# A change to a kernel

A Trainium2 kernel in raw Bass. Each change is traced through the code before it is run; then its result is given, and at the end why.

## The inputs

From the reference program:

~~~python
D_MODEL = 1024
BATCH = 1
SEQ = 256
DEPTH = 2
DEC_BATCH = 1
DEC_SEQ = 256
PAST_LEN = 128
PLE_DIM = 256
N_MIXERS = 2
N_MLA_LAYERS = (DEPTH + 1) // 2
N_GDN_LAYERS = DEPTH // 2
MLA_HEADS = 8
MLA_NOPE_DIM = 128
MLA_ROPE_DIM = 64
MLA_V_DIM = 128
MLA_Q_LORA = 256
MLA_KV_LORA = 128
MLA_IN_DIM = MLA_Q_LORA + MLA_KV_LORA + MLA_ROPE_DIM
ROPE_THETA = 10000.0
Q_BLOCK = 128
GDN_HEADS = 8
GDN_DK = 128
GDN_DV = 128
GDN_CONV = 5
GDN_CHUNK = 64
GDN_QKV_DIM = 2 * GDN_HEADS * GDN_DK + GDN_HEADS * GDN_DV
GDN_IN_DIM = GDN_QKV_DIM + GDN_HEADS * GDN_DV + 4 * GDN_HEADS
N_EXPERTS = 16
D_EXPERT = 1024
EC_CAPACITY_FACTOR = 2
NORM_EPS = 1e-6
kernel_name = 'hybrid_mla_gdn_ec_encoder'
~~~

The reference program's inputs, by name, type and shape:

~~~text
x_prompt: float32 [1, 256, 1024]
x_sample: float32 [1, 256, 1024]
p_prompt: float32 [2, 1, 256, 256]
p_sample: float32 [2, 1, 256, 256]
norm_mix_g: float32 [2, 1024]
norm_ffn_g: float32 [2, 1024]
norm_ple_g: float32 [2, 1024]
final_norm_g: float32 [1024]
mla_w_in: float32 [1, 1024, 448]
mla_q_norm_g: float32 [1, 256]
mla_w_qb: float32 [1, 256, 1536]
mla_kv_norm_g: float32 [1, 128]
mla_w_kvb: float32 [1, 128, 2048]
mla_w_out: float32 [1, 1024, 1024]
gdn_w_in: float32 [1, 1024, 4128]
gdn_conv_w: float32 [1, 5, 3072]
gdn_A_log: float32 [1, 2, 8]
gdn_dt_bias: float32 [1, 2, 8]
gdn_norm_g: float32 [1, 128]
gdn_w_out: float32 [1, 1024, 1024]
moe_w_router: float32 [2, 1024, 16]
moe_w_gate: float32 [2, 16, 1024, 1024]
moe_w_up: float32 [2, 16, 1024, 1024]
moe_w_down: float32 [2, 16, 1024, 1024]
ple_w_proj: float32 [2, 256, 1024]
ple_w_gate: float32 [2, 1024, 1024]
~~~

## The kernel

This version passes the check below. Parts that the changes do not touch are left out, as marked.

~~~python
from contextlib import ExitStack
import numpy as np
import concourse.bass as bass
from concourse import mybir
P = 128
F32 = mybir.dt.float32
U32 = mybir.dt.uint32
ALU = mybir.AluOpType
ACT = mybir.ActivationFunctionType
AX_X = mybir.AxisListType.X
D = 1024
KD = D // P
NS = 2
SEQ = 256
T = NS * SEQ
NJ = T // P
NT = SEQ // P
# ... lines 18 to 24 left out
NE = 16
FE = 1024
CAP = 2 * SEQ // NE
NSLOT = 8
SLOTW = 4096
HALF = 512
GRP = 4
NQ = NE // GRP
NTOK = NS * CAP
# ... lines 34 to 42 left out
GH = 8
# ... lines 44 to 50 left out
    def __init__(self, sem, name, n, readers, before=None):
# ... lines 52 to 65 left out
        before = [x for x in range(i % len(self.readers)) if self.readers[x] == r]
# ... lines 67 to 76 left out
        self.order, self.first, self.banks = [], first, banks
# ... lines 78 to 88 left out
def trunk_kernel(nc, x_prompt, x_sample, p_prompt, p_sample, norm_mix_g, norm_ffn_g, norm_ple_g,
# ... lines 90 to 93 left out
    with ExitStack() as ctx:
# ... lines 95 to 101 left out
        xn = sb("xn", [P, NJ, D])
        xt = sb("xt", [P, KD, T])
        work = sb("work", [P, D])
        ident = sb("ident", [P, P])
        ones = sb("ones", [P, P])
        diag32 = sb("diag32", [P, 32])
        token = sb("token", [P, NT])
        gains = sb("gains", [P, 64])
        ffn_gains = sb("ffn_gains", [P, 4, 4])
# ... lines 111 to 118 left out
        cs = sb("cs", [P, 2, NT, ROPE // 2])
# ... lines 120 to 128 left out
        psum = ctx.enter_context(nc.psum_tensor("banks", [P, NBANK, HALF], F32))
# ... lines 130 to 142 left out
        w_mo = [slot(3, HEADS, HALF), slot(4, HEADS, HALF)]
# ... lines 144 to 147 left out
        qrr = xt[:, 4:8, :].rearrange("p k t -> p (k t)").rearrange("p (j w) -> p j w", j=NJ)
        ot = xt[:, :, :]
        rows = misc[0:64, 5632:5760]
        oh = xt[:, 0:4, :]
        sc = xt[:, 4:8, :].rearrange("p q (j t) -> p q j t", j=NJ)
# ... lines 153 to 158 stand in the diff
        soft = work[:, 640:704].rearrange("p (j e) -> p j e", j=NJ)
        topv = sb("topv", [32, CAP])
        topi = sb("topi", [32, CAP], U32)
        topf = sb("topf", [32, CAP])
        gcol = sb("gcol", [P, NQ, NS])
        spread = hid_t[0:32, :, :, :].rearrange("p a b w -> p (a b w)").rearrange("p (a c) -> p a c", c=CAP)
# ... lines 165 to 178 left out
        pad = misc[:, 0:1040].rearrange("p (b s w) -> p b s w", b=2, s=NS)
        cacc = misc[:, 1040:2064].rearrange("p (b s w) -> p b s w", b=2, s=NS)
# ... lines 181 to 188 left out
        flat_xn = xn[:, :, :].rearrange("p j d -> p (j d)")
# ... lines 190 to 198 left out
        o_acc = xn[:, :, :].rearrange("p j (h w) -> p j h w", h=GH)
        gw_out = [slot(2, KD, HALF), xt[:, :, :]]
        got = misc[:, 0:4096].rearrange("p (h t) -> p h t", h=HEADS)
        fg = misc[:, 5120:6144]
        banks = Ring()
# ... lines 204 to 228 left out
        def lane(q, a):
            d, s, m = a // 2, a % 2, q % 2
            n = m if d == 0 else 1 - m
            return d, s, n, NT * s + n
# ... lines 233 to 291 left out
        def user_before(m):
            return max(x for x in range(m) if slot_of(0, x) == slot_of(0, m))
        def last_user(r):
            return max(x for x in range(NPIECE) if slot_of(0, x) == place(0, r))
        def nth_load(l, m):
            return sum(slot_of(l, x) == slot_of(l, m) for x in range(m + 1))
# ... lines 298 to 304 stand in the diff
        lay = []
        for l in range(2):
            L = Layer()
            lay.append(L)
            L.no = l
            prev = lay[0] if l else None
# ... lines 311 to 345 left out
            L.s_xt = stage("ffn_xt", KD, AV, before=s_xt1 if l else s_xt0)
            L.s_lg = stage("router", 1, ["dve"], before=prev and prev.s_ib)
            L.s_lgt = stage("router_t", 1, ["dve"], before=L.s_lg)
            L.s_at = stage("aff_t", 1, ["dve"], before=L.s_lgt)
            L.s_gt = stage("top_t", 1, ["dve"], before=L.s_at)
# ... lines 351 to 356 stand in the diff
        x_in = [sem(f"x_in{j}") for j in range(NJ)]
        consts, ident_done = sem("consts"), sem("ident_done")
        act_link, dve_link, pool_link = sem("act_link"), sem("dve_link"), sem("pool_link")
        sq_done, rstd_done, xn_act, xn_dve = sem("sq_done"), sem("rstd_done"), sem("xn_act"), sem("xn_dve")
        lat_sq, lat_rstd = sem("lat_squares"), sem("lat_rstd")
# ... lines 362 to 380 left out
        use = {}
# ... lines 382 to 406 left out
        def _(sp):
            for j in range(NJ):
                x = (x_prompt, x_sample)[j // NT]
                sp.dma_start(h[:, j, :], x[0, (j % NT) * P:(j % NT + 1) * P, :]).then_inc(x_in[j], 16)
# ... lines 411 to 414 left out
            for f in range(2):
                sp.dma_start(w_mo[f], wo[:, :, f * HALF:(f + 1) * HALF]).then_inc(loaded[3 + f], 16)
            def load_piece(l, m):
                if m < 4:
                    kind, n = ("gate", "up")[m // 2], 0
                elif m >= NPIECE - 2:
# ... lines 421 to 430 left out
                elif m == EXTRA + 1:
                    sp.dma_start(slot(slot_n, 4, D)[:, 2:4, :], src[:, kh, 2:4, :]).then_inc(loaded[slot_n], 16)
                elif m == NPIECE - 1:
# ... lines 434 to 437 left out
            for l in LAYERS:
                if l == 1:
# ... lines 440 to 442 left out
                    for u in range(8):
# ... lines 444 to 446 left out
                        sp.dma_start(slot(6 + u % 2, KD, HALF), wi[:, :, u * HALF:(u + 1) * HALF]).then_inc(loaded[6 + u % 2], 16)
                    wo = gdn_w_out[0].rearrange("(k p) n -> p k n", p=P)
                    sp.wait_ge(*core["d"].full(16))
                    sp.dma_start(gw_out[1], wo[:, :, HALF:D]).then_inc(gdn_out1_in, 16)
                    sp.wait_ge(*core["z6"].full(QS))
                    sp.dma_start(gw_out[0], wo[:, :, 0:HALF]).then_inc(loaded[2], 16)
# ... lines 453 to 471 left out
                for m in range(EXTRA + 1, NPIECE):
                    if m == NARROW + 7:
# ... lines 474 to 476 left out
                        for s, x in enumerate((p_prompt, p_sample)):
                            sp.dma_start(pin(l)[:, NT * s:NT * s + NT, :],
# ... lines 479 to 482 left out
                for f in range(2):
                    sp.wait_ge(moe_sem["w_used"], last_user(4 + f) + 1 + L.done["w_used"])
                    n = ple_slot(l, 2 + f)
                    sp.dma_start(slot(n, KD, HALF), wg[:, :, f * HALF:(f + 1) * HALF]).then_inc(loaded[n], 16)
                if l == 1:
                    sp.wait_ge(moe_sem["scat_in_psum"], 8 * NQ + L.done["scat_in_psum"])
                    sp.dma_start(fg, final_norm_g.partition_broadcast(P)).then_inc(fg_in, 16)
            for j in range(NJ):
                y = (y_prompt, y_sample)[j // NT]
                sp.wait_ge(out_ready, j + 1)
                sp.dma_start(y[0, (j % NT) * P:(j % NT + 1) * P, :], xn[:, j, :]).then_inc(out_done, 16)
            sp.wait_ge(out_done, 16 * NJ)
        @block.gpsimd
        def _(pool):
# ... lines 497 to 502 left out
            link(pool.memset(ident[:, :], 0.0))
            link(pool.affine_select(out=ident[:, :], in_=ident[:, :], compare_op=ALU.not_equal, fill=1.0,
# ... lines 505 to 514 left out
            link(pool.iota(token[:, :], pattern=[[P, NT]], base=0, channel_multiplier=1,
# ... lines 516 to 529 left out
            pool.dma_start(ffn_gains[:, :, :], norm_ffn_g.rearrange("l (a p k) -> p (l a) k", a=2, k=4)).then_inc(tab_in, 16)
            pool.dma_start(alog[:, 0, :], gdn_A_log.rearrange("l d h -> (l d h)").partition_broadcast(P)).then_inc(alog_in, 16)
            pool.dma_start(alog[:, 1, :], gdn_dt_bias.rearrange("l d h -> (l d h)").partition_broadcast(P)).then_inc(alog_in, 16)
            def gdn_pool():
# ... lines 534 to 536 left out
                def decay_terms(q):
# ... lines 538 to 540 left out
                    for a in range(4):
                        d, s, n, j = lane(q, a)
                        g = fac[:, F_G, j, 8 * d + 4 * f:8 * d + 4 * f + 4].unsqueeze(2).to_broadcast([P, 4, P])
# ... lines 544 to 584 left out
        def half(j, f, name):
            dst, src = xn[:, j, f * HALF:(f + 1) * HALF], h[:, j, f * HALF:(f + 1) * HALF]
# ... lines 587 to 589 left out
        def added(eng, name, j, f):
# ... lines 591 to 596 left out
            elif prev in ("ffn0", "ffn1"):
                eng.wait_ge(moe_sem["scat_free"], 8 * NQ * int(prev[3]) + 8 * (NQ - 1) + 2 * j + f + 1)
            else:
                eng.wait_ge(ple_added, 2 * NJ * int(prev[3]) + 2 * j + f + 1)
        def norm_act(act, name, j):
            i = norm_no[name]
            for f in range(2):
# ... lines 604 to 606 left out
                act.activation(junk, h[:, j, f * HALF:(f + 1) * HALF], ACT.Square, scale=1.0 / 32, accum_out=s).then_inc(sq_done, 1)
# ... lines 608 to 612 left out
            if name not in ("mix0", "last"):
                act.wait_ge(rstd_done, NJ * i + j + 1)
                dst, src = half(j, 0, name)
                act.activation(dst, src, ACT.Copy, scale=rstd[:, j:j + 1]).then_inc(xn_act, 1)
# ... lines 617 to 620 left out
        def xt_out(eng, which, st, row, from_=None):
            for k in range(KD):
# ... lines 623 to 625 left out
                src, dst, g = psum[:, banks.bank(st, k), :], xt[:, k, :], (from_ or gain)(row + k)
# ... lines 627 to 632 left out
        def _(act):
# ... lines 634 to 640 left out
            def copy_out(st, i, dst, cols=HALF, banks=banks):
                act.wait_ge(*st.full(i + 1))
                act.activation(dst, psum[:, banks.bank(st, i), 0:cols], ACT.Copy).then_inc(st.freed(i)[0], 1)
# ... lines 644 to 692 left out
            def gdn_act():
# ... lines 694 to 709 left out
                for c in range(25):
                    if c < 24:
# ... lines 712 to 716 left out
                        act.activation(pad[:, c % 2, :, 2:258],
                                       psum[:, banks.bank(s_qkv, c), :].rearrange("p (s w) -> p s w", s=NS), ACT.Copy).then_inc(s_qkv.freed(c)[0], 1)
# ... lines 719 to 736 left out
                def values_in(i):
                    act.wait_ge(*s_vt.full(i + 1))
                    for j in range(NJ):
                        ins = act.activation(vnat[:, j, i, :], psum[:, natural_banks.bank(s_vt, i), j * P:(j + 1) * P], ACT.Copy,
# ... lines 741 to 755 left out
                def start_level(q):
                    if q >= 2:
                        act.wait_ge(*core["dt5"].full(q - 1))
                    act.activation(c_u1[q % 2], diag32[:, :].unsqueeze(1).to_broadcast([P, 16, 32]), ACT.Copy).then_inc(u1_init, 1)
# ... lines 760 to 762 left out
                    for g in range(4):
                        gs = slice(32 * g, 32 * g + 32)
                        ins = act.activation(c_mc[gs, :, :], c_m[q % 2][gs, :, gs], ACT.Copy)
                    ins.then_inc(mc_done, 1)
                def spread_u(q, v):
# ... lines 768 to 770 left out
                    for h_ in range(4):
                        hs = slice(32 * h_, 32 * h_ + 32)
                        ins = act.activation(c_ux[min(q, 1)][hs, :, :, hs], src[hs, :, :, :], ACT.Copy)
                    ins.then_inc(core["ut"].freed(4 * q + v)[0], 1)
                def end_levels(q):
# ... lines 776 to 780 left out
                    for g in range(4):
                        gs, u0 = slice(32 * g, 32 * g + 32), 8 * (g // 2)
                        ins = act.activation(c_t64[gs, :, 32 * (g % 2):32 * (g % 2) + 32], c_t1[q % 2][gs, u0:u0 + 8, :], ACT.Copy)
                    ins.then_inc(t64_done, 1)
                def spread_inverse(q):
                    if q:
                        act.wait_ge(*core["vn"].full(4 * q))
                    for g in range(4):
                        gs = slice(32 * g, 32 * g + 32)
                        ins = act.activation(c_u[gs, :, gs], c_u1[q % 2][gs, :, :], ACT.Copy)
                    ins.then_inc(uf_done, 1)
                def join64(q):
                    src = bank(apply_banks, "dt5", q, 32)
                    act.wait_ge(t64_done, q + 1)
                    act.activation(c_t64[32:64, :, 0:32], src[32:64, 0:8, :], ACT.Copy)
                    act.activation(c_t64[64:96, :, 32:64], src[64:96, 8:16, :], ACT.Copy).then_inc(core["dt5"].freed(q)[0], 1)
                def keep(ring_, name, i, dst, w):
                    act.activation(dst, bank(ring_, name, i, w), ACT.Copy).then_inc(core[name].freed(i)[0], 1)
# ... lines 799 to 887 left out
                def turned(k):
                    act.wait_ge(*s_gt.full(k + 1))
                    act.activation(got[:, k, :], psum[:, turn_banks.bank(s_gt, k), :], ACT.Copy,
# ... lines 891 to 898 left out
            for l in LAYERS:
# ... lines 900 to 910 left out
                def scatter_weights():
                    act.wait_ge(gcol_done, l + 1)
                    for q in range(0, NQ, 2):
                        act.wait_ge(*L.s_st.full(q + 1))
                        for s in range(NS):
# ... lines 916 to 927 stand in the diff
                    for i in range(4 * part, 4 * part + 4):
# ... lines 929 to 945 stand in the diff
                            project_out(1)
                        act.wait_ge(moe_sem["w_used"], piece("down", ex - 1, 1) + 1 + L.done["w_used"])
                        i = (ex - 1) % GRP
                        for s in range(NS):
                            ins = act.activation(ybuf[32 * i:32 * i + 32, s, 0:HALF], psum[32 * s:32 * s + 32, 5, :], ACT.Copy)
# ... lines 951 to 955 left out
                    elif ex % GRP == 2:
                        gather_out(ex // GRP + 1)
# ... lines 958 to 971 left out
        def _(pe):
            def turn_xn(st, name, late=None):
                i = norm_no[name]
                def turn(k, j):
                    if k % 4 == 0 or (late and j < NJ - 1):
                        pe.wait_ge(xn_dve if k >= 4 else xn_act, NJ * i + j + 1)
                    return pe.transpose(psum[:, banks.bank(st, k), j * P:(j + 1) * P], xn[:, j, k * P:(k + 1) * P], ident[:, :])
# ... lines 979 to 1002 left out
            def turn_narrow(st, copied, src):
                copied.wait_read(pe, 0)
                banks.claim(pe, st, 0)
                pe.transpose(psum[:, banks.bank(st, 0), 0:P], src, ident[:, :]).then_inc(st.filled, 1)
# ... lines 1007 to 1010 left out
            pe.transpose(psum[:, banks.bank(s_vec, 0), 0:NROWS], rows[0:NROWS, :], ident[0:NROWS, 0:NROWS]).then_inc(s_vec.filled, 1)
            pe.transpose(psum[:, banks.bank(s_vec, 1), 0:CONV * 24], conv_rows, ident[0:CONV * 24, 0:CONV * 24]).then_inc(s_vec.filled, 1)
# ... lines 1013 to 1018 left out
            for j in range(NJ):
                pe.wait_ge(lat_norm, j + 1)
                for g in range(3):
                    mm = pe.transpose(psum[:, banks.bank(s_lt, g), j * P:(j + 1) * P], lat[:, j, g * P:(g + 1) * P], ident[:, :])
# ... lines 1023 to 1025 left out
            for j in range(NJ):
                mm = pe.transpose(psum[:, banks.bank(s_lt, 3), j * P:(j + 1) * P], krd[:, j, :], ident[:, :])
# ... lines 1028 to 1039 left out
            for i in range(2 * NJ):
                j, f = i // 2, i % 2
                product(s_v, i, lambda k: kvt[:, j * P:(j + 1) * P], lambda k: wkv[:, 4 * f:4 * f + 4, NOPE:NOPE + DV], 1, HALF)
            pe.wait_ge(rope_q, 1)
            for g in range(4):
                banks.claim(pe, s_qrt, g)
                for j in range(NJ):
                    mm = pe.transpose(psum[:, banks.bank(s_qrt, g), j * P:(j + 1) * P], qrr[:, j, g * P:(g + 1) * P], ident[:, :])
# ... lines 1048 to 1052 left out
            def score_pair(i):
                s = i // HEADS
                keys = slice(s * SEQ, (s + 1) * SEQ)
                def part(hd, qh):
                    q0 = s * SEQ + qh * P
                    return psum[:, sc_banks.bank(s_sc, s * HEADS + hd), qh * SEQ:(qh + 1) * SEQ], slice(q0, q0 + P)
# ... lines 1059 to 1072 left out
            for i in range(18):
                if i % 2 == 0 and i + 2 < 16:
                    score_pair(i + 2)
                if 1 <= i < 17:
# ... lines 1077 to 1079 left out
                    for kk in range(2):
                        for qh in range(2):
                            mm = pe.transpose(psum[:, pt_banks.bank(s_pt, g), kk * SEQ + qh * P:kk * SEQ + (qh + 1) * P],
                                              prob[:, g % 2, qh * SEQ + kk * P:qh * SEQ + (kk + 1) * P], ident[:, :])
                    mm.then_inc(s_pt.filled, 1)
                if i >= 2:
# ... lines 1086 to 1088 left out
                    product(s_ot, g, lambda k: vv[:, NT * s + k, hd * DV:(hd + 1) * DV],
                            lambda k: pt[:, g % 2, k * SEQ:(k + 1) * SEQ], 2, SEQ, banks=ot_banks)
            s_ot.wait_read(pe, 15)
            for i in range(2 * NJ):
# ... lines 1093 to 1095 left out
                product(s_mo, i, lambda k: ot[:, k, j * P:(j + 1) * P], lambda k: w_mo[f][:, k, :], HEADS, HALF)
            def gdn_pe():
# ... lines 1098 to 1100 left out
                for c in range(24):
                    if c % 4 == 0:
                        wait_use(pe, f"gdn_in{c // 4}")
                    w = slot(6 + (c // 4) % 2, KD, HALF)
# ... lines 1105 to 1107 left out
                    if c == 2:
                        pe.wait_ge(ba_dve, 3)
                        banks.claim(pe, s_cum, 0)
                        for a, masks_ in enumerate(((TRI_LE, TRI_GE), (TRI_GT, TRI_LT))):
                            for d in range(2):
                                c0 = 32 * (2 * a + d)
                                mm = pe.matmul(psum[:, banks.bank(s_cum, 0), c0:c0 + 32], tri[:, masks_[d], :], fac[:, F_G, :, 8 * d:8 * d + 8],
# ... lines 1115 to 1124 left out
                    if c == 20:
                        s_nrm.wait_read(pe, 3)
                        banks.claim(pe, s_nt, 0)
                        for j in range(NJ):
                            mm = pe.transpose(psum[:, banks.bank(s_nt, 0), j * P:(j + 1) * P], head_ss[:, j * P:(j + 1) * P], ident[:, :])
# ... lines 1130 to 1141 left out
                def natural(st, c0, first):
                    for i in range(first, first + 4):
                        pe.wait_ge(silu_q, c0 + i + 1)
# ... lines 1145 to 1165 left out
                def build_kk(q, a):
                    d, s, n, j = lane(q, a)
                    i, c0, tok = 4 * q + a, GH + 4 * (q // 2), slice(j * P, (j + 1) * P)
# ... lines 1169 to 1173 left out
                def build_qk(q, a):
                    d, s, n, j = lane(q, a)
                    c0, tok = 4 * (q // 2), slice(j * P, (j + 1) * P)
                    four(build_banks, "qk", 4 * q + a, lambda g: qkv[:, GH + c0 + g, tok], lambda g: qkv[:, c0 + g, tok])
                def level_z(q, v):
# ... lines 1179 to 1183 left out
                    for u in range(16):
                        r0, c0 = 32 * (u % 4), P * (u // 4)
# ... lines 1186 to 1237 left out
                def z6(q):
# ... lines 1239 to 1242 left out
                    for x in range(8):
                        c = slice(64 * x, 64 * x + 64)
# ... lines 1245 to 1247 left out
                def du6(q):
# ... lines 1249 to 1253 left out
                    for x in range(8):
                        c = slice(64 * x, 64 * x + 64)
# ... lines 1256 to 1258 left out
                def four_heads(q, a):
                    return slice(4 * (q // 2), 4 * (q // 2) + 4)
                def with_state(name, q, a):
                    d, s, n, j = lane(q, a)
                    i, c0 = 4 * (q // 2) + a, (GH if name == "ks" else 0) + 4 * (q // 2)
                    core["st"].wait_read(pe, i)
                    four(apply_banks, name, i, lambda g: qkv[:, c0 + g, j * P:(j + 1) * P],
# ... lines 1266 to 1276 left out
                def turn_heads(half):
                    pe.wait_ge(gated, NJ * (half + 1))
                    for k in range(4 * half, 4 * half + 4):
                        turn_banks.claim(pe, s_gt, k)
                        for j in range(NJ):
                            mm = pe.transpose(psum[:, turn_banks.bank(s_gt, k), j * P:(j + 1) * P], o_acc[:, j, k, :], ident[:, :])
# ... lines 1283 to 1290 left out
                for p in range(QS + 1):
# ... lines 1292 to 1328 left out
                    elif p == 0:
# ... lines 1330 to 1339 left out
                    elif p:
# ... lines 1341 to 1402 left out
            for l in LAYERS:
# ... lines 1404 to 1412 left out
                for t in range(NT):
                    mm = pe.transpose(psum[0:32, banks.bank(L.s_at, 0), t * P:(t + 1) * P],
                                      aff[:, t, :, :].rearrange("p s e -> p (s e)"), ident[:, :])
# ... lines 1416 to 1418 left out
                pe.transpose(psum[0:32, banks.bank(L.s_gt, 0), 0:32], topv[:, :], ident[0:32, 0:32]).then_inc(L.s_gt.filled, 1)
                pe.wait_ge(spread_done, l + 1)
                for s in range(NS):
                    product(L.s_ib, s, lambda k: ones[0:32, :], lambda k: spread[:, 16 * s:16 * s + 16, :], 1, HALF)
                pe.wait_ge(onehot_done, 4 * (l + 1))
                L.s_ib.wait_read(pe, 1)
                def turn_onehot(q):
                    who = ("act", "dve")[q % 2]
                    if q < 2:
                        pe.wait_ge(moe_sem["gather_read_" + who], 2 + L.done["gather_read_" + who])
                    else:
                        L.s_st.wait_read(pe, q - 2)
# ... lines 1431 to 1439 stand in the diff
                                L.s_st.wait_read(pe, 2 + kp)
                        if kp >= 2:
                            who = ("act", "dve")[kp % 2]
                            pe.wait_ge(moe_sem["gather_read_" + who], 2 * q + 1 + L.done["gather_read_" + who])
                        for k in range(2):
                            for s in range(NS):
                                o = psum[:, 6 + kp % 2, k * 256 + s * P:k * 256 + (s + 1) * P]
                                c0 = (2 * kp + k) * P
                                for t in range(NT):
                                    mm = pe.matmul(o, xn[:, NT * s + t, c0:c0 + P], oh[:, NT * s + t, q * P:(q + 1) * P],
                                                   start=(t == 0), stop=(t == NT - 1))
                        mm.then_inc(moe_sem["gather_in_psum"], 1)
                def unit_product(kind, n, bank, tokens):
                    for kh in range(2):
# ... lines 1454 to 1459 left out
                        elif m == NPIECE - 1:
# ... lines 1461 to 1463 left out
                        for k in range(4):
                            if k == 2 and m in (EXTRA + 1, NPIECE - 1):
                                pe.wait_ge(loaded[r], 16 * (L.base[r] + nth_load(l, m)))
                            for f in range(2):
                                mm = pe.matmul(psum[64 * f:64 * f + 64, bank, :], tokens(4 * kh + k), w[k][:, k, f * HALF:(f + 1) * HALF],
                                               start=(kh == 0 and k == 0), stop=(kh == 1 and k == 3))
                        mm.then_inc(moe_sem["w_used"], 1)
                def turn_hidden(n):
# ... lines 1472 to 1474 left out
                    for ft in range(4):
                        mm = pe.transpose(psum[:, 4, ft * P:(ft + 1) * P], hid[:, ft * P:(ft + 1) * P], ident[:, :])
                    mm.then_inc(moe_sem["hid_t_in_psum"], 1)
                def scatter(q):
                    pe.wait_ge(moe_sem["y_read_act"], GRP * (q + 1) + L.done["y_read_act"])
                    pe.wait_ge(moe_sem["y_read_dve"], GRP * (q + 1) + L.done["y_read_dve"])
                    for g in range(8):
# ... lines 1482 to 1484 left out
                        elif q == NQ - 2:
                            pe.wait_ge(moe_sem["pp_read"], 7 + g + L.done["pp_read"])
                        elif q < NQ - 1:
                            who = ("act", "dve")[g]
                            pe.wait_ge(moe_sem["gather_read_" + who], 2 * (q + 2) + L.done["gather_read_" + who])
                        else:
                            pe.wait_ge(moe_sem["scat_free"], 8 * q + L.done["scat_free"])
                        pe.matmul(psum[:, 6 + g % 2, :], sc[:, q, j, :], ybuf[:, j // NT, f * HALF:(f + 1) * HALF],
# ... lines 1493 to 1499 left out
                def turn_p():
                    wait_use(pe, f"ple_p{l}")
                    for k in range(2):
                        who = ("act", "dve")[k]
                        pe.wait_ge(moe_sem["gather_read_" + who], 2 * NQ + L.done["gather_read_" + who])
                        for j in range(NJ):
                            mm = pe.transpose(psum[:, 6 + k, j * P:(j + 1) * P], pin(l)[:, j, k * P:(k + 1) * P], ident[:, :])
                        mm.then_inc(moe_sem["p_t_in_psum"], 1)
                def project_p(part):
                    pe.wait_ge(moe_sem["p_t_read"], 2 + L.done["p_t_read"])
                    for i in range(4 * part, 4 * part + 4):
                        j, f = i // 2, i % 2
                        b = ple_bank(i)
                        for k in range(2):
# ... lines 1514 to 1533 stand in the diff
                            gather(q + 1)
                        if ex == PPE + 1:
                            turn_p()
                        if ex == PPE + 2:
                            project_p(1)
                    if ex:
# ... lines 1540 to 1546 left out
                        if ex == 1:
                            pe.wait_ge(gcol_done, l + 1)
                            for q in range(NQ):
                                turn_onehot(q)
                scatter(NQ - 1)
                turn_xn(L.s_pxt, f"ple{l}", (moe_sem["scat_free"], 8 * NQ * (l + 1)))
                for key in (f"ple_g0{l}", f"ple_g1{l}"):
                    wait_use(pe, key)
                for i in range(8):
                    j, f = i // 2, i % 2
                    product(L.s_pg, i, lambda k: xt[:, k, j * P:(j + 1) * P], lambda k: slot(ple_slot(l, 2 + f), KD, HALF)[:, k, :], KD, HALF,
                            L.s_pxt if i == 0 else None)
        @block.vector
        def _(dve):
# ... lines 1561 to 1565 left out
            def norm(name, j):
# ... lines 1567 to 1570 left out
                if name == "mix0":
                    dst, src = half(j, 0, name)
                    dve.tensor_scalar(dst, src, rstd[:, j:j + 1], None, ALU.mult).then_inc(xn_act, 1)
                if name == "last":
                    dve.scalar_tensor_tensor(out=xn[:, j, :], in0=h[:, j, :], scalar=rstd[:, j:j + 1], in1=fg,
                                             op0=ALU.mult, op1=ALU.mult).then_inc(out_ready, 1)
                else:
                    dst, src = half(j, 1, name)
                    dve.tensor_scalar(dst, src, rstd[:, j:j + 1], None, ALU.mult).then_inc(xn_dve, 1)
            def copy_out(st, i, dst, cols=HALF, banks=banks):
                dve.wait_ge(*st.full(i + 1))
                dve.tensor_copy(dst, psum[:, banks.bank(st, i), 0:cols]).then_inc(st.freed(i)[0], 1)
# ... lines 1583 to 1617 left out
            def tables(a):
                return cs[:, a, :, :].unsqueeze(1).to_broadcast([P, NS, NT, 32])
            def by_seq(ap):
                return ap.rearrange("p (s t) w -> p s t w", s=NS)
# ... lines 1622 to 1630 left out
            for g in range(4):
                dve.wait_ge(*s_lt.full(g + 1))
                dst = qlt[:, g, :] if g < 2 else (kvt if g == 2 else krt)
                src = psum[:, banks.bank(s_lt, g), :]
                if g < 3:
                    dve.tensor_scalar(dst, src, gains[:, ROW_QN + g:ROW_QN + g + 1], None, ALU.mult).then_inc(s_lt.freed(g)[0], 1)
                else:
                    dve.tensor_copy(dst, src).then_inc(s_lt.freed(g)[0], 1)
            for i in range(1, HEADS, 2):
                copy_out(s_qn, i, qt[:, i, :])
            for j in range(NJ):
# ... lines 1642 to 1644 left out
                cb = cs[:, 0, j % NT, :].unsqueeze(1).to_broadcast([P, HEADS, 32])
                sb_ = cs[:, 1, j % NT, :].unsqueeze(1).to_broadcast([P, HEADS, 32])
# ... lines 1647 to 1662 left out
            for i in range(1, 2 * NJ, 2):
                copy_out(s_v, i, vv[:, i // 2, HALF:D])
# ... lines 1665 to 1693 left out
            for i in range(2 * NJ):
                j, f = i // 2, i % 2
                dve.wait_ge(*s_mo.full(i + 1))
                hv = h[:, j, f * HALF:(f + 1) * HALF]
# ... lines 1698 to 1701 left out
            def gdn_dve():
# ... lines 1703 to 1709 left out
                link(dve.tensor_tensor(y, ba[:, :, 16:32], alog[:, 1, :].unsqueeze(1).to_broadcast([P, NJ, 16]), ALU.add))
# ... lines 1711 to 1721 left out
                dve.tensor_tensor(fac[:, F_G, :, :], x, alog[:, 0, :].unsqueeze(1).to_broadcast([P, NJ, 16]), ALU.mult).then_inc(ba_dve, 1)
# ... lines 1723 to 1767 left out
                dve.tensor_tensor(lb, lb, kfac[:, 1, :, :].unsqueeze(2).to_broadcast([P, NJ, 2, GH]), ALU.subtract).then_inc(lb_done, 1)
# ... lines 1769 to 1818 left out
                def join5(q):
                    src = bank(apply_banks, "du5", q, 32)
                    dve.wait_ge(uf_done, q + 1)
                    for d in range(2):
                        us = slice(8 * d, 8 * d + 8)
# ... lines 1824 to 1866 left out
                def gate_out(f, a):
                    j = lane(2 * f + 1, a)[3]
                    hs = slice(4 * f, 4 * f + 4)
# ... lines 1870 to 1952 left out
                for i in range(2 * NJ):
                    j, f = i // 2, i % 2
                    dve.wait_ge(*s_go.full(i + 1))
                    hv = h[:, j, f * HALF:(f + 1) * HALF]
# ... lines 1957 to 1960 left out
            for l in LAYERS:
# ... lines 1962 to 1969 left out
                dve.tensor_tensor(soft, lg, rs[:, 12:16].unsqueeze(2).to_broadcast([P, NJ, NE]), ALU.subtract).then_inc(soft_n, 1)
# ... lines 1971 to 1974 left out
                dve.tensor_tensor(aff.rearrange("p n s e -> p s n e"), soft.rearrange("p (s n) e -> p s n e", s=NS),
                                  rs[:, 12:16].rearrange("p (s n) -> p s n", s=NS).unsqueeze(3).to_broadcast([P, NS, NT, NE]),
# ... lines 1977 to 1980 left out
                for r in range(CAP // 8):
# ... lines 1982 to 1984 left out
                    if r < CAP // 8 - 1:
# ... lines 1986 to 1988 left out
                dve.tensor_tensor(spread, topf[:, :].unsqueeze(1).to_broadcast([32, 32, CAP]),
                                  diag32[0:32, :].unsqueeze(2).to_broadcast([32, 32, CAP]), ALU.mult).then_inc(spread_done, 1)
                dve.wait_ge(*L.s_gt.full(1))
                g0 = psum[0:32, banks.bank(L.s_gt, 0), :]
                for i in range(GRP):
                    ins = dve.tensor_copy(gcol[32 * i:32 * i + 32, :, :],
                                          g0[:, 0:NS * NE].rearrange("p (s q e) -> p q s e", s=NS, q=NQ)[:, :, :, i])
# ... lines 1996 to 1998 left out
                for s in range(NS):
                    dve.wait_ge(*L.s_ib.full(s + 1))
                    for t in range(NT):
                        dve.tensor_scalar(oh[:, NT * s + t, :], psum[:, banks.bank(L.s_ib, s), :],
                                          token[:, t:t + 1], None, ALU.is_equal).then_inc(onehot_done, 1)
                    dve.wait_ge(onehot_done, 4 * l + 2 * s + 2)
                    dve.sem_inc(L.s_ib.freed(s)[0], 1)
                def scatter_weights():
                    for q in range(1, NQ, 2):
                        dve.wait_ge(*L.s_st.full(q + 1))
                        for s in range(NS):
# ... lines 2010 to 2021 stand in the diff
                    for g in range(8):
                        j, f = g // 2, g % 2
                        dve.wait_ge(moe_sem["scat_in_psum"], 8 * q + g + 1 + L.done["scat_in_psum"])
                        hv = h[:, j, f * HALF:(f + 1) * HALF]
# ... lines 2026 to 2039 stand in the diff
                            gather_out(ex // GRP + 1)
                        if ex == PPE + 1:
                            for k in range(2):
                                dve.wait_ge(moe_sem["p_t_in_psum"], k + 1 + L.done["p_t_in_psum"])
                                dve.tensor_copy(ptt(l)[:, k, :], psum[:, 6 + k, :]).then_inc(moe_sem["p_t_read"], 1)
                    if ex:
                        dve.wait_ge(moe_sem["w_used"], piece("down", ex - 1, 1) + 1 + L.done["w_used"])
                        i = (ex - 1) % GRP
                        for s in range(NS):
                            ins = dve.tensor_copy(ybuf[32 * i:32 * i + 32, s, HALF:D], psum[64 + 32 * s:96 + 32 * s, 5, :])
# ... lines 2050 to 2052 left out
                scatter_add(NQ - 1)
                dve.wait_ge(moe_sem["scat_free"], 8 * NQ + L.done["scat_free"])
                norm(f"ple{l}", NJ - 1)
                xt_out(dve, "dve", L.s_pxt, ROW_PLE + 8 * l)
                for i in range(8):
# ... lines 2058 to 2060 left out
                    dve.tensor_tensor(prod[:, i % 2, :], gate[:, i % 2, :], pp(l)[:, j, f * HALF:(f + 1) * HALF],
                                      ALU.mult).then_inc(ple_mult, 1)
                    dve.wait_ge(ple_mult, 8 * l + i + 1)
                    hv = h[:, j, f * HALF:(f + 1) * HALF]
# ... lines 2065 to 2091 left out
~~~

## The check

Each version is built for the chip and then run in the instruction-level simulator with its race detector on. The run must end, and the outputs must be finite and agree with the reference within bounds. A version can fail by a data race, a semaphore race, a deadlock, NaN or inf, wrong values, a read of memory that it has not written, or a refusal by the build. The simulator fills memory that was never written with NaN and refuses most reads of bytes that still belong to an earlier tile.

## Change 1, to the kernel above

~~~diff
--- before.py
+++ after.py
@@ -153,6 +153,7 @@
         xg = misc[:, 0:4096].rearrange("p (b k e c) -> p b k e c", b=2, k=KD, e=GRP)
         ybuf = misc[:, 4096:6144].rearrange("p (s d) -> p s d", s=NS)
         sg, hid = work[:, 0:HALF], work[:, HALF:D]
+        first_rows = [hid, sg]
         aff = work[:, 0:64].rearrange("p (n s e) -> p n s e", n=NT, s=NS)
         afft = work[0:32, 64:320]
         lgt = work[:, 512:640]
@@ -298,7 +299,7 @@
         def ple_slot(l, n):
             return place(l, 2 + n)
         PER_LAYER = {"p_t_in_psum": 2, "p_t_read": 2, "pp_in_psum": 8, "pp_read": 8,
-                     "gather_in_psum": 4 * NQ, "gather_read_act": 2 * NQ, "gather_read_dve": 2 * NQ,
+                     "gather_in_psum": 4 * NQ + 4, "gather_read_act": 2 * NQ + 2, "gather_read_dve": 2 * NQ + 6,
                      "w_used": NPIECE, "silu_done": NE, "hid_done": NE, "hid_t_in_psum": NE, "hid_t_done": NE,
                      "y_read_act": NE, "y_read_dve": NE, "scat_in_psum": 8 * NQ, "scat_free": 8 * NQ}
         moe_sem = {n: sem(n) for n in PER_LAYER}
@@ -351,6 +352,9 @@
             L.s_ib = stage("idx_rows", 2, ["dve"], before=L.s_gt)
             L.s_st = stage("scatter_t", 4, AV, before=prev and prev.s_st)
             L.done = {n: l * c for n, c in PER_LAYER.items()}
+            L.first_in, L.rows_act, L.rows_dve = (L.done[n] for n in ("gather_in_psum", "gather_read_act", "gather_read_dve"))
+            for n, c in (("gather_in_psum", 4), ("gather_read_act", 2), ("gather_read_dve", 6)):
+                L.done[n] += c
             L.s_pxt = stage("ple_xt", KD, AV, before=L.s_xt)
             L.s_pg = stage("ple_gate", 8, ["act"], before=prev and prev.s_pg)
         vec_in, tab_in, out_done = sem("vec_in"), sem("tab_in"), sem("out_done")
@@ -916,12 +920,16 @@
                             ins = act.activation(sc[:, q, 2 * s:2 * s + 2, :], psum[:, 6, s * SEQ:(s + 1) * SEQ], ACT.Copy,
                                                  scale=gcol[:, q, s:s + 1])
                         ins.then_inc(L.s_st.freed(q)[0], 1)
-                def gather_out(q):
-                    for kp in (0, 2):
+                def gather_first_rows():
+                    for e in range(2):
+                        act.wait_ge(moe_sem["gather_in_psum"], L.first_in + e + 1)
+                        act.activation(first_rows[e][:, 0:256], psum[:, 5 - e, 0:256], ACT.Copy).then_inc(moe_sem["gather_read_act"], 1)
+                def gather_out(q, kps=(0, 2), es=slice(0, GRP)):
+                    for kp in kps:
                         act.wait_ge(moe_sem["gather_in_psum"], 4 * q + kp + 1 + L.done["gather_in_psum"])
                         for k in (2 * kp, 2 * kp + 1):
-                            src = psum[:, 6, (k % 2) * 256:(k % 2 + 1) * 256].rearrange("p (s e c) -> p s e c", s=NS, e=GRP)
-                            dst = xg[:, q % 2, k, :, :].rearrange("p e (s c) -> p s e c", s=NS)
+                            src = psum[:, 6, (k % 2) * 256:(k % 2 + 1) * 256].rearrange("p (s e c) -> p s e c", s=NS, e=GRP)[:, :, es, :]
+                            dst = xg[:, q % 2, k, es, :].rearrange("p e (s c) -> p s e c", s=NS)
                             ins = act.activation(dst, src, ACT.Copy, scale=ffn_gain(8 * l + k))
                         ins.then_inc(moe_sem["gather_read_act"], 1)
                 def project_out(part):
@@ -929,17 +937,21 @@
                         act.wait_ge(moe_sem["pp_in_psum"], i + 1 + L.done["pp_in_psum"])
                         act.activation(pp(l)[:, i // 2, (i % 2) * HALF:(i % 2 + 1) * HALF], psum[:, 6 + i % 2, :],
                                        ACT.Copy).then_inc(moe_sem["pp_read"], 1)
-                gather_out(0)
+                gather_first_rows()
                 for ex in range(NE + 1):
                     if ex < NE:
                         act.wait_ge(moe_sem["w_used"], piece("gate", ex, 1) + 1 + L.done["w_used"])
                         if ex:
                             act.wait_ge(moe_sem["hid_done"], ex + L.done["hid_done"])
                         act.activation(sg, psum[:, 2 * (ex % 2), :], ACT.Silu).then_inc(moe_sem["silu_done"], 1)
+                    if ex == 1:
+                        gather_out(0, (0,), slice(2, GRP))
                     if ex:
                         act.wait_ge(moe_sem["hid_t_in_psum"], ex + L.done["hid_t_in_psum"])
                         act.activation(hid_t[:, (ex - 1) % 2, :, :], psum[:, 4, :].rearrange("p (k c) -> p k c", k=4),
                                        ACT.Copy).then_inc(moe_sem["hid_t_done"], 1)
+                        if ex == 1:
+                            gather_out(0, (2,), slice(2, GRP))
                         if ex % GRP == 2 and ex // GRP + 1 < NQ:
                             gather_out(ex // GRP + 1)
                         if ex == PPE + 2:
@@ -1431,9 +1443,39 @@
                     for j in range(NJ):
                         mm = pe.transpose(psum[:, 6 + q % 2, j * P:(j + 1) * P], oh[:, j, q * P:(q + 1) * P], ident[:, :])
                     mm.then_inc(L.s_st.filled, 1)
+                def gather_first():
+                    for e in range(2):
+                        for t in range(NT):
+                            for s in range(NS):
+                                for f in range(2):
+                                    g = 32 * (2 * s + f)
+                                    mm = pe.matmul(psum[g:g + 32, 5 - e, :], oh[:, NT * s + t, 32 * e:32 * e + 32],
+                                                   xn[:, NT * s + t, f * HALF:(f + 1) * HALF], start=(t == 0), stop=(t == NT - 1))
+                        mm.then_inc(moe_sem["gather_in_psum"], 1)
+                    for e in range(2):
+                        pe.wait_ge(moe_sem["gather_read_act"], L.rows_act + e + 1)
+                        pe.wait_ge(moe_sem["gather_read_dve"], L.rows_dve + e + 1)
+                        for b in range(4):
+                            mm = pe.transpose(psum[:, 6 + e, b * P:(b + 1) * P], first_rows[e][:, b * P:(b + 1) * P], ident[:, :])
+                        mm.then_inc(moe_sem["gather_in_psum"], 1)
+                def gather_rest(kps):
+                    for kp in kps:
+                        if kp < 2:
+                            pe.wait_ge(moe_sem["gather_read_dve"], L.rows_dve + 4 + 2 * kp)
+                        else:
+                            who = ("act", "dve")[kp % 2]
+                            pe.wait_ge(moe_sem["gather_read_" + who], 1 + L.done["gather_read_" + who])
+                        for k in range(2):
+                            for s in range(NS):
+                                o = psum[:, 6 + kp % 2, k * 256 + s * P + 64:k * 256 + (s + 1) * P]
+                                c0 = (2 * kp + k) * P
+                                for t in range(NT):
+                                    mm = pe.matmul(o, xn[:, NT * s + t, c0:c0 + P], oh[:, NT * s + t, 64:P],
+                                                   start=(t == 0), stop=(t == NT - 1))
+                        mm.then_inc(moe_sem["gather_in_psum"], 1)
                 def gather(q):
                     for kp in range(4):
-                        if q and kp < 2:
+                        if kp < 2:
                             if q >= 2:
                                 pe.wait_ge(moe_sem["scat_free"], 8 * (q - 1) + L.done["scat_free"])
                             else:
@@ -1514,20 +1556,26 @@
                             mm = pe.matmul(psum[:, b, :], ptt(l)[:, k, j * P:(j + 1) * P], w_proj(l)[:, k, f * HALF:(f + 1) * HALF],
                                            start=(k == 0), stop=(k == 1))
                         mm.then_inc(moe_sem["pp_in_psum"], 1)
-                gather(0)
+                gather_first()
                 for ex in range(NE + 1):
                     if ex < NE:
                         q, i = ex // GRP, ex % GRP
-                        if i == 0:
+                        if ex < 2:
+                            pe.wait_ge(moe_sem["gather_read_dve"], L.rows_dve + 2 * ex + 4)
+                        elif ex == 2 or i == 0:
                             for who in ("act", "dve"):
                                 pe.wait_ge(moe_sem["gather_read_" + who], 2 * (q + 1) + L.done["gather_read_" + who])
                         if ex >= 2:
                             pe.wait_ge(moe_sem["hid_done"], ex - 1 + L.done["hid_done"])
                         unit_product("gate", ex, 2 * (ex % 2), lambda k: xg[:, q % 2, k, i, :])
+                    if ex == 1:
+                        gather_rest((0, 1))
                     if ex:
                         turn_hidden(ex - 1)
                     if ex < NE:
                         unit_product("up", ex, 2 * (ex % 2) + 1, lambda k: xg[:, q % 2, k, i, :])
+                        if ex == 1:
+                            gather_rest((2, 3))
                         if i == 1 and q:
                             scatter(q - 1)
                         if i == 2 and q + 1 < NQ:
@@ -2010,12 +2058,24 @@
                             ins = dve.tensor_scalar(sc[:, q, 2 * s:2 * s + 2, :], psum[:, 7, s * SEQ:(s + 1) * SEQ],
                                                     gcol[:, q, s:s + 1], None, ALU.mult)
                         ins.then_inc(L.s_st.freed(q)[0], 1)
-                def gather_out(q):
-                    for kp in (1, 3):
+                def gather_first_rows():
+                    for e in range(2):
+                        dve.wait_ge(moe_sem["gather_in_psum"], L.first_in + e + 1)
+                        dve.tensor_copy(first_rows[e][:, 256:HALF], psum[:, 5 - e, 256:HALF]).then_inc(moe_sem["gather_read_dve"], 1)
+                    gains_l = ffn_gains[:, :, :].rearrange("p a k -> p (a k)")
+                    for e in range(2):
+                        dve.wait_ge(moe_sem["gather_in_psum"], L.first_in + e + 3)
+                        src = psum[:, 6 + e, :].rearrange("p (b s f c) -> p b s f c", b=4, s=NS, f=2)
+                        for f in range(2):
+                            g = gains_l[:, 8 * l + 4 * f:8 * l + 4 * f + 4].unsqueeze(2).unsqueeze(3).to_broadcast([P, 4, NS, CAP])
+                            dve.tensor_tensor(xg[:, 0, 4 * f:4 * f + 4, e, :].rearrange("p k (s c) -> p k s c", s=NS), src[:, :, :, f, :], g,
+                                              ALU.mult).then_inc(moe_sem["gather_read_dve"], 1)
+                def gather_out(q, kps=(1, 3), es=slice(0, GRP)):
+                    for kp in kps:
                         dve.wait_ge(moe_sem["gather_in_psum"], 4 * q + kp + 1 + L.done["gather_in_psum"])
                         for k in (2 * kp, 2 * kp + 1):
-                            src = psum[:, 7, (k % 2) * 256:(k % 2 + 1) * 256].rearrange("p (s e c) -> p s e c", s=NS, e=GRP)
-                            dst = xg[:, q % 2, k, :, :].rearrange("p e (s c) -> p s e c", s=NS)
+                            src = psum[:, 7, (k % 2) * 256:(k % 2 + 1) * 256].rearrange("p (s e c) -> p s e c", s=NS, e=GRP)[:, :, es, :]
+                            dst = xg[:, q % 2, k, es, :].rearrange("p e (s c) -> p s e c", s=NS)
                             ins = dve.tensor_scalar(dst, src, ffn_gain(8 * l + k), None, ALU.mult)
                         ins.then_inc(moe_sem["gather_read_dve"], 1)
                 def scatter_add(q):
@@ -2026,14 +2086,18 @@
                         dve.tensor_tensor(hv, hv, psum[:, 6 + g % 2, :], ALU.add).then_inc(moe_sem["scat_free"], 1)
                         if q == NQ - 1 and f == 0 and j:
                             norm(f"ple{l}", j - 1)
-                gather_out(0)
+                gather_first_rows()
                 for ex in range(NE + 1):
+                    if ex == 1:
+                        gather_out(0, (1,), slice(2, GRP))
                     if ex < NE:
                         dve.wait_ge(moe_sem["w_used"], piece("up", ex, 1) + 1 + L.done["w_used"])
                         dve.wait_ge(moe_sem["silu_done"], ex + 1 + L.done["silu_done"])
                         dve.tensor_tensor(hid.rearrange("p (k q) -> p q k", k=4), sg.rearrange("p (q k) -> p q k", k=4),
                                           psum[:, 2 * (ex % 2) + 1, :].rearrange("p (q k) -> p q k", k=4),
                                           ALU.mult).then_inc(moe_sem["hid_done"], 1)
+                        if ex == 1:
+                            gather_out(0, (3,), slice(2, GRP))
                         if ex % GRP == 1 and ex > GRP:
                             scatter_add(ex // GRP - 1)
                         if ex % GRP == 2 and ex // GRP + 1 < NQ:
~~~

### Trace

1. Hunks in diff order.
 - `first_rows = [hid, sg]`: aliases work[:, 512:1024] and work[:, 0:512].
 - `PER_LAYER`: gather_in_psum 16 to 20, gather_read_act 8 to 10, gather_read_dve 8 to 14.
 - Layer setup: saves `L.first_in`, `L.rows_act`, `L.rows_dve`, then raises `L.done` by 4, 2, 6.
 - ACT: `gather_first_rows` reads banks 5 and 4, columns 0:256. `gather_out` gains `kps` and `es`; quarter 0 is drained at ex == 1.
 - PE: `gather_first` (banks 5, 4, then 6, 7), `gather_rest` (banks 6, 7), and new waits before the gates.
 - DVE: `gather_first_rows` copies columns 256:512 of banks 5 and 4, then multiplies banks 6 and 7 into xg. `gather_out` is split likewise.

2. Do the counts agree? PE adds four in `gather_first` (two products, two transposes), four in `gather_rest`, and four for each of q = 1..3: 20. ACT adds 2 + 2 + 6 = 10. DVE adds 2 copies, 4 multiplies, 2 + 6 drains: 14. With layer 0 bases, `L.done` is 4, 2, 6 and layer 1 starts at 20, 10, 14. These match `PER_LAYER`. Each semaphore has one incrementing engine in the printed lines, so no foreign increment can meet a wait.

3. Are the first matmuls well formed? For e = 0, `g = 32 * (2 * s + f)` gives 0, 32, 64, 96; the stationary operand is 32 slots wide and the moving operand is 512 columns, one bank. The order is t outside s and f, so four groups are open in bank 5 together. The Trainium skill's PSUM page limits the start clear to the written quadrants, and each group owns one quadrant. The t = 1 product therefore adds to its own sum. e = 1 does the same in bank 4.

4. Is the transposed layout right? Row 32*(2s+f)+c, column 128b+p becomes partition p, column 128b+64s+32f+c. `"p (b s f c)"` decodes that. The value is xn column 512f+128b+p, which old `gather` puts in chunk k = 4f+b. The destination `xg[:, 0, 4 * f:4 * f + 4, e, :]` is that chunk. Gains columns 8l+4f+b flatten `ffn_gains` [P, 4, 4], the index passed as `ffn_gain(8 * l + k)`. The helper's body is left out; flat indexing fits the table's shape. Output, source and broadcast all have shape [P, 4, 2, 32].

5. Do hid and sg hold live data? `soft`, `lgt`, `aff` and `afft` lie there. PE passes `onehot_done >= 4 * (l + 1)` before `gather_first`, and top_t, spread and the one-hot rows follow all router work. ACT now writes hid[:, 0:256], formerly written only by DVE in this phase, but it starts from `gather_in_psum`, after that PE wait. The e = 1 transpose reads sg before gate 0 in PE order; ACT's Silu into sg waits for gate 0's `w_used`. DVE's product into hid waits for up 0. Both overwrites close.

6. Are the transpose inputs complete? e = 0 waits for rows_act+1 and rows_dve+1, e = 1 for +2 on both. All 512 columns and all 128 rows were copied. DVE then reaches +3, +4 for bank 6 and +5, +6 for bank 7.

7. First gates. ex = 0 waits for rows_dve+4: both f halves of expert 0 are in xg. ex = 1 waits for rows_dve+6: expert 1. ex = 2 waits for 2 + done on both engines, after experts 2 and 3 are drained. ex = 4 still waits for 4 + done through `i == 0`.

8. Quarter 0's remainder at ex = 1. kp = 0 waits for rows_dve+4 before bank 6; kp = 1 waits for rows_dve+6 before bank 7. kp = 2 needs one ACT drain, kp = 3 one DVE drain. Outputs cover columns 64:128 of each s block, and `es = slice(2, GRP)` reads just those. Each t pair closes before the next start in the bank.

9. Is there a cycle? PE: gate 1, rest kp 0,1, turn_hidden(0), up 1, rest kp 2,3. ACT: Silu 1, drain kp 0, hid_t 0, drain kp 2. DVE: product 0, drain kp 1, product 1, drain kp 3. PE's kp 2 needs ACT's kp 0, which precedes ACT's wait for hid_t; kp 3 needs DVE's kp 1, which precedes DVE's wait for up 1. Then `turn_onehot(0)` and (1) wait for 2 + done, which both drains supply. No cycle shows. At q = 1, `gather` waits for 3 + done before kp 2 and 3, supplied by the first drain of `gather_out(1)`. The last quarter's counts end at 8 + done, as `turn_p` expects.

10. Are banks 4 and 5 ordered between PE and readers? Later, bank 4 is written by `turn_hidden(0)` and bank 5 by the down product, both after PE waited for both copy engines. While e = 1 writes bank 4, the readers are on bank 5. PE against readers closes.

11. What orders ACT and DVE against each other on these banks? ACT waits `L.first_in + e + 1` and runs `act.activation(first_rows[e][:, 0:256], psum[:, 5 - e, 0:256], ACT.Copy)`. DVE waits for the same value and runs `dve.tensor_copy(first_rows[e][:, 256:HALF], psum[:, 5 - e, 256:HALF])`. At value 1 both may read bank 5 on all 128 partitions; at value 2 both may read bank 4. Neither waits for `gather_read_act` or `gather_read_dve` of the other. The bytes are disjoint by column, so no byte race exists.

12. Do disjoint columns suffice? The PSUM page of the Trainium skill says that a ScalarE read and a VectorE read in one bank and one 32-partition quadrant collide, even at disjoint columns, with an error and mostly wrong read data. Every quadrant is shared here. The neighbouring drains avoid this: `gather_out` uses bank 6 for ACT and 7 for DVE; Silu and the product use different banks; the ybuf copies of bank 5 use partitions 0:64 on ACT and 64:128 on DVE. The new pair has neither separation.

13. Weighing. Counts, layout, lifetimes and slot reuse close. What remains is the unordered ACT and DVE pair on bank 5, then bank 4, released by the same increment in each layer. It comes before any later result. Whether the detector reports two reads is not settled by the printed lines; if it covers only pairs with a write, nothing else found would fail. The forecast is a PSUM bank conflict at the first row copies, held with moderate confidence.

Verdict before the run: it fails with a data race (chance of passing: 47 in 100).

### Result

The version failed with a data race.

~~~text
PsumBankConflict: PSUM bank conflict (core 0): Activation READ(banks) and the earlier DVE READ(banks) both use PSUM bank 5, partitions 0-31, and nothing orders them: the earlier instruction is DVE instruction #254 and engine Activation is only synchronized with DVE instructions through #253.
Prior Instruction I-8805 : DVE TensorCopy wait:S[gather_in_psum]>=1 out=[dt.float32@work_set+768:[[1024, 128], [1, 256]]] in=[dt.float32@banks_set+2816:[[4096, 128], [1, 256]]]  update:S[gather_read_dve]++1
Current Instruction I-950 : ACT Activation wait:S[gather_in_psum]>=1 out=[dt.float32@work_set+512:[[1024, 128], [1, 256]]] in=[dt.float32@banks_set+2560:[[4096, 128], [1, 256]], 0, 1, 0] func=ActivationFunctionType.Copy  update:S[gather_read_act]++1
~~~

## Trying a fix

Steps 11 and 12 found it: DVE #254 reads bank 5 columns 256:512 and the Activation columns 0:256, both after `gather_in_psum` reaches 1, sharing partitions 0-31. Splitting both copies by partition half mends bank 5 and the same slip on bank 4.

~~~diff
--- before.py
+++ after.py
@@ -924,5 +924,5 @@
                     for e in range(2):
                         act.wait_ge(moe_sem["gather_in_psum"], L.first_in + e + 1)
-                        act.activation(first_rows[e][:, 0:256], psum[:, 5 - e, 0:256], ACT.Copy).then_inc(moe_sem["gather_read_act"], 1)
+                        act.activation(first_rows[e][0:64, :], psum[0:64, 5 - e, :], ACT.Copy).then_inc(moe_sem["gather_read_act"], 1)
                 def gather_out(q, kps=(0, 2), es=slice(0, GRP)):
                     for kp in kps:
@@ -2062,5 +2062,5 @@
                     for e in range(2):
                         dve.wait_ge(moe_sem["gather_in_psum"], L.first_in + e + 1)
-                        dve.tensor_copy(first_rows[e][:, 256:HALF], psum[:, 5 - e, 256:HALF]).then_inc(moe_sem["gather_read_dve"], 1)
+                        dve.tensor_copy(first_rows[e][64:P, :], psum[64:P, 5 - e, :]).then_inc(moe_sem["gather_read_dve"], 1)
                     gains_l = ffn_gains[:, :, :].rearrange("p a k -> p (a k)")
                     for e in range(2):
~~~

ACT keeps quadrants 0 and 1, DVE quadrants 2 and 3, the separation that the `ybuf` copies already use on bank 5. Together they still fill all 128 rows and 512 columns before each transpose, and no count or wait moves. The remaining risk is a later fault hidden by this early stop, such as an unordered earlier user of bank 4 or of `work`; the printed waits show none, so a pass is likely. Chance of passing: 83 in 100.

The patched version passed the check.

The pass confirms the cause: the conflict is gone with every count and wait unchanged. The patch cures it and adds no order. The two copies may still overlap, now in different quadrants, and no part of the change is given up, though each copy now runs over 512 columns on 64 partitions. The bank 4 half was not tested alone, and the patched version was not run on a chip.

## Why change 1 failed

The PSUM page of the Trainium skill gives the rule that decides the case: two engines may not be in one bank and one 32-partition quadrant at once, two reads included. Before the change, quarter 0 was drained only by `gather_out`, with ACT on bank 6 and DVE on bank 7. A chip would be harmed when the reads overlap: an error and mostly wrong read data. No chip run is shown.

The trace in hindsight. The forecast was right, and by the real cause, which steps 11 and 12 hold. The recount gives 20, 10 and 14 increments per layer, as step 2 says. The doubt in step 13, whether two reads are reported, is settled: the message names READ and READ. The pass of the patched version, which keeps the split gather and all its counts, supports the layout in steps 3 and 4, including the gain index that rested on the left-out helper. It also agrees with step 9, which found no cycle. No second fault showed.

To carry over. When any two of TensorE, ScalarE and VectorE access PSUM, two reads included, check that they use different banks or different 32-partition quadrants, or that a semaphore orders them; disjoint columns of one bank and quadrant do not suffice.
